# A change to a kernel

A Trainium2 kernel in raw Bass. Each change is traced through the code before it is run; then its result is given, and at the end why.

## The inputs

From the reference program:

~~~python
D_MODEL = 2048
BATCH = 1
SEQ = 256
DEPTH = 1
DEC_BATCH = 1
DEC_SEQ = 32
PAST_LEN = 256
CHUNK = 64
Q_BLOCK = 128
ROPE_THETA = 500000.0
EPS = 1e-6
A_HEADS = 8
A_KV_HEADS = 2
A_HEAD_DIM = 128
A_ROT = A_HEAD_DIM // 4
A_WIDTH = A_HEADS * A_HEAD_DIM
IDX_HEADS = 16
IDX_DIM = 64
IDX_ROT = IDX_DIM // 4
TOPK_MAX = 256
B_HEADS = 8
Q_LORA = 512
KV_LORA = 512
NOPE_DIM = 128
ROPE_DIM = 64
V_DIM = 128
B_WIDTH = B_HEADS * V_DIM
SPLIT_SIZES = (A_WIDTH, A_KV_HEADS * A_HEAD_DIM, A_KV_HEADS * A_HEAD_DIM, A_WIDTH,
               IDX_HEADS * IDX_DIM, IDX_DIM, IDX_HEADS,
               Q_LORA, KV_LORA, ROPE_DIM, B_WIDTH, 2 * D_MODEL)
PROJ_WIDTH = sum(SPLIT_SIZES)
kernel_name = 'dsa_mla_gated_hybrid_stream_step'
_drawn_inputs = setup_inputs
def setup_inputs(seed: int = 0) -> dict:
    key = jax.random.key(seed)
    ks = jax.random.split(key, 20)
    f32 = jnp.float32
    nrm = lambda k, shape, s: jax.random.normal(k, shape, f32) * s
    return {
        'x_prompt': nrm(ks[0], (BATCH, SEQ, D_MODEL), 1.0),
        'x_sample': nrm(ks[1], (DEC_BATCH, DEC_SEQ, D_MODEL), 1.0),
        'cache_a_k': nrm(ks[2], (DEPTH, DEC_BATCH, PAST_LEN, A_KV_HEADS, A_HEAD_DIM), 1.0),
        'cache_a_v': nrm(ks[3], (DEPTH, DEC_BATCH, PAST_LEN, A_KV_HEADS, A_HEAD_DIM), 1.0),
        'cache_idx_k': nrm(ks[4], (DEPTH, DEC_BATCH, PAST_LEN, IDX_DIM), 1.0),
        'cache_mla_ckv': nrm(ks[5], (DEPTH, DEC_BATCH, PAST_LEN, KV_LORA), 1.0),
        'cache_mla_krope': nrm(ks[6], (DEPTH, DEC_BATCH, PAST_LEN, ROPE_DIM), 1.0),
        'norm_g': 1.0 + nrm(ks[7], (DEPTH, D_MODEL), 0.01),
        'w_in': nrm(ks[8], (DEPTH, D_MODEL, PROJ_WIDTH), D_MODEL ** -0.5),
        'w_uq': nrm(ks[9], (DEPTH, Q_LORA, B_HEADS, NOPE_DIM + ROPE_DIM), Q_LORA ** -0.5),
        'q_norm_g': 1.0 + nrm(ks[10], (DEPTH, Q_LORA), 0.01),
        'kv_norm_g': 1.0 + nrm(ks[11], (DEPTH, KV_LORA), 0.01),
        'w_uk': nrm(ks[12], (DEPTH, KV_LORA, B_HEADS, NOPE_DIM), KV_LORA ** -0.5),
        'w_uv': nrm(ks[13], (DEPTH, KV_LORA, B_HEADS, V_DIM), KV_LORA ** -0.5),
        'w_o_a': nrm(ks[14], (DEPTH, A_WIDTH, D_MODEL), A_WIDTH ** -0.5),
        'w_o_b': nrm(ks[15], (DEPTH, B_WIDTH, D_MODEL), B_WIDTH ** -0.5),
        'w_out': nrm(ks[16], (DEPTH, D_MODEL, D_MODEL), D_MODEL ** -0.5),
        'final_g': 1.0 + nrm(ks[17], (D_MODEL,), 0.01),
    }
def setup_inputs(seed=0):
    import zlib
    import numpy as np
    out = dict(_drawn_inputs(seed))
    spreads = {}
    factors = {'cache_mla_krope': 3.687,
     'norm_g': 5.558,
     'q_norm_g': 8.0,
     'kv_norm_g': 5.511,
     'final_g': 5.651}
    for name, (base, spread) in spreads.items():
        noise = np.random.default_rng([zlib.crc32(name.encode()), seed]).standard_normal(out[name].shape)
        drawn = base * np.exp(spread * noise) if base else spread * noise
        out[name] = __import__('jax').numpy.asarray(drawn.astype(out[name].dtype))
    for name, factor in factors.items():
        out[name] = (out[name] * factor).astype(out[name].dtype)
    return out
~~~

## The kernel

This version passes the check below. Parts that the changes do not touch are left out, as marked.

~~~python
from contextlib import ExitStack
import numpy as np
import concourse.bass as bass
from concourse import mybir
F32 = mybir.dt.float32
F32R = mybir.dt.float32r
ALU = mybir.AluOpType
ACT = mybir.ActivationFunctionType
AX_X = mybir.AxisListType.X
P = 128
D_MODEL = 2048
SEQ, DEC, PAST = 256, 32, 256
NTOK = DEC + SEQ
NKEY = PAST + NTOK
# ... lines 15 to 19 left out
IDX_HEADS, IDX_DIM = 16, 64
B_HEADS, NOPE, ROPE = 8, 128, 64
LORA = 512
KD = D_MODEL // P
KL = LORA // P
KH = KD // 2
# ... lines 26 to 31 left out
COL_AQ, COL_AK, COL_AV, COL_AGATE, COL_IQ, COL_IK, COL_IW, COL_CQ, COL_CKV, COL_KR, COL_BGATE, COL_MG, PROJ = (
    0, 1024, 1280, 1536, 2560, 3584, 3648, 3664, 4176, 4688, 4752, 5776, 9872)
TOK = [(0, DEC), (DEC, P), (DEC + P, P)]
NEW = PAST
PROMPT = PAST + DEC
QUARTER = KD // 4
PARTS = [(0, 2), (2, 2), (4, 2), (6, 2), (8, 4), (12, 4)]
WARM = 10
OUT_BANKS = ((4, 5, 6), (0, 1, 7))
RAW = 4
G_SMALL, G_IQ, G_AK, G_AV, G_CQ, G_AQ, G_FILL_A, G_FILL_B, G_MG, G_GATE, G_END = 0, 1, 5, 6, 7, 11, 15, 19, 23, 31, 39
# ... lines 43 to 45 left out
STEP_UQ = 2 * G_FILL_B
STEP_UKT = STEP_UQ + 4
# ... lines 48 to 59 left out
def pieces_done(q):
    return 5 if q in (2 * STEP_UK, 2 * STEP_MG) else 1
def freed_by(q):
    return q - (7 if (q // 2) - 2 in DIRECT else 3)
PIECE = KH // 2
AHEAD = 2
def piece_cols(q):
# ... lines 67 to 72 stand in the diff
class Tally:
    def __init__(self, sem):
        self.sem, self.n, self.it, self.per = sem, 0, None, 0
    def add(self, ins):
        ins.then_inc(self.sem, 1)
        self.n += 1
# ... lines 79 to 82 left out
        self.it, self.per, self.start = it, per, self.n
    def leave(self, turns):
        assert self.n - self.start == self.per, (self.n - self.start, self.per)
        self.n, self.it = self.start + self.per * turns, None
# ... lines 87 to 99 left out
UNITS = attention_units()
# ... lines 101 to 119 left out
def hybrid_layer(nc, d):
    def rows(ap, k):
        return ap.rearrange("(k p) n -> p k n", p=P)
    w_in = rows(d["w_in"], KD)
# ... lines 124 to 130 left out
    with ctx:
        def sem(name):
            return ctx.enter_context(nc.semaphore(name))
        def at(name, shape, offset, dtype=F32):
# ... lines 135 to 138 left out
        def row(start, *parts):
            made = []
            for name, shape, *dtype in parts:
                t, start = at(name, shape, start, *dtype)
                start = -(-start // 32) * 32
                made.append(t)
            return (*made, start)
        (norm_g, x_hi, x_lo, small_t, raw, w_hi, w_lo, ident, ones, rope_tab, lora_g, small_u, x_rstd, o_base) = row(
            -(-nc.sbuf_base // 64) * 64,
            ("norm_g_sb", [P, KD]), ("x_hi", [P, KD, NTOK], F32R), ("x_lo", [P, KD, NTOK], F32R), ("small_t", [P, 16]),
            ("raw", [P, RAW, 2048]),
            ("w_hi", [P, 2, 2048], F32R), ("w_lo", [P, 2, 2048], F32R), ("ident_sb", [P, P]), ("ones", [P, P]),
            ("rope_sb", [P, 6, NTOK]), ("lora_g", [P, 2, KL]), ("small_u", [P, 12]),
            ("x_rstd", [P, 1, NTOK]))
# ... lines 153 to 155 left out
        z_stage, z_shuf, z_cos, sq_z, lat_var, lat_r, _ = row(
            o_base, ("z_stage", [P, 2, 2, NTOK]), ("z_shuf", [P, 2, NTOK]), ("z_cos", [P, 2, NTOK]),
            ("sq_z", [P, KL, NTOK]), ("lat_var", [P, 2, NTOK]), ("lat_r", [P, 2, NTOK]))
        og_lo, _ = at("og_lo", [P, 16, NTOK], o_base, F32R)
        at_x = arena + 8 * NKEY
        at_f = at_x + 32 * NKEY
# ... lines 162 to 182 stand in the diff
        qn_t, kb_t, qr_z, at_v = row(
            at_y, ("qn_t", [P, 8, NTOK]), ("kb_t", [P, B_HEADS, SEQ]), ("qr_z", [P, 4, NTOK]))
        qr_t = qr_z
        vb, v_end = at("vb", [P, 2, 1024], at_v)
        qr_swap, at_q = at("qr_swap", [P, 4, NTOK], at_v)
        q_abs, q_end = at("q_abs", [P, 2, LORA], at_q)
        assert max(v_end, q_end) <= at_l
        qa_hi, qa_lo, o_abs, a_end = row(at_l, ("qa_hi", [P, 2, KL, P], F32R), ("qa_lo", [P, 2, KL, P], F32R),
                                         ("o_abs", [P, 2, P]))
        o_lat, _ = at("o_lat", [P, 2, KL, P], at_l)
        assert a_end <= at_l + 32 * NTOK
        ckv_old, _ = at("ckv_old", [P, 2, LORA], at_l + 32 * NTOK + 4 * LORA)
        merge_g, _ = at("merge_g", [P, 32, NTOK], at_f - 32 * NTOK)
        og_hi, gate_t, gate_x, y_a, y_b, _ = row(
            at_y + 64 * NTOK, ("og_hi", [P, 16, NTOK], F32R), ("gate_t", [P, 2, 2, NTOK]),
            ("gate_x", [P, 2, 2, NTOK]), ("y_a", [P, 2, NTOK]), ("y_b", [P, 2, NTOK]))
        m_hi, m_lo = x_hi, x_lo
        h_tok, _ = at("h_tok", [P, 3, D_MODEL], at_f - 32 * NTOK)
        final_g, h_sum, h_sq, h_ss, _ = row(
            at_y + 64 * NTOK, ("final_g_sb", [P, D_MODEL]), ("h_sum", [P, 2, 3, 512]), ("h_sq", [P, 512]),
# ... lines 203 to 209 stand in the diff
            slot = group % 4 if group < G_AK else group % 2
            return z_stage[:, slot, :, :] if slot < 2 else sq_z[:, 2 * slot - 4:2 * slot - 2, :]
        raw_landed = [sem(f"raw_landed{i}") for i in range(RAW)]
        hi_done, lo_done, step_done = sem("hi_done"), sem("lo_done"), sem("step_done")
        pair_read, stage_used = sem("pair_read"), sem("stage_used")
        x_landed = [sem(f"x_landed{i}") for i in range(len(PARTS))]
        small_landed = [sem(f"small_landed{i}") for i in range(len(PARTS))]
        hi_begun, lo_begun = sem("hi_begun"), sem("lo_begun")
        halves_cleared = sem("halves_cleared")
        rope_landed, lora_g_landed = sem("rope_landed"), sem("lora_g_landed")
        consts_landed, past_landed, va_landed = sem("consts_landed"), sem("past_landed"), sem("va_landed")
        ckv_past_landed, res_landed, fg_landed = sem("ckv_past_landed"), sem("res_landed"), sem("fg_landed")
        xsq_done, xss_done, xsum_ready, xvar_done, xroot_done = (
            sem(n) for n in ("xsq_done", "xss_done", "xsum_ready", "xvar_done", "xroot_done"))
        xhi_done, xlo_done = sem("xhi_done"), sem("xlo_done")
        small_copied, roped, tr_ready, tr_copied = (sem(n) for n in ("small_copied", "roped", "tr_ready", "tr_copied"))
        idx_ready, relu_done, idx_added = sem("idx_ready"), sem("relu_done"), sem("idx_added")
        sq_done, sumsq_ready, lat_var_done, lat_root_done, lat_normed = (
            sem(n) for n in ("sq_done", "sumsq_ready", "lat_var_done", "lat_root_done", "lat_normed"))
        lat_hi, lat_lo, past_lat_hi, past_lat_lo, tok_ready, tok_copied = (
            sem(n) for n in ("lat_hi", "lat_lo", "past_lat_hi", "past_lat_lo", "tok_ready",
                             "tok_copied"))
        h_weighted, h_rstd, h_ready_act = sem("h_weighted"), sem("h_rstd"), sem("h_ready_act")
        ones_set, h_cleared, gate_mixed = sem("ones_set"), sem("h_cleared"), sem("gate_mixed")
        scores_ready, scores_read, neg_ready, p_ready, pn_ready = (
            sem(n) for n in ("scores_ready", "scores_read", "neg_ready", "p_ready", "pn_ready"))
        pt_ready, pt_copied, o_ready, o_copied = (sem(n) for n in ("pt_ready", "pt_copied", "o_ready", "o_copied"))
        uq_ready, uq_copied, q_roped = sem("uq_ready"), sem("uq_copied"), sem("q_roped")
        qabs_ready, qabs_copied, qat_ready, qa_hi_done, qa_lo_done = (
            sem(n) for n in ("qabs_ready", "qabs_copied", "qat_ready", "qa_hi_done", "qa_lo_done"))
        ckv_old_landed, oabs_ready, oabs_copied, oabs_turned = (
            sem(n) for n in ("ckv_old_landed", "oabs_ready", "oabs_copied", "oabs_turned"))
        uk_ready, uk_copied, uv_ready, uv_copied = (sem(n) for n in ("uk_ready", "uk_copied", "uv_ready", "uv_copied"))
        gate_ready, gate_used, gated_hi_done, gated_lo_done = (
            sem(n) for n in ("gate_ready", "gate_used", "gated_hi_done", "gated_lo_done"))
        y_read, m_done, merge_done = sem("y_read"), sem("m_done"), sem("merge_done")
        raw_read, rows_ready, h_added, h_squared, h_ready = (
            sem(n) for n in ("raw_read", "rows_ready", "h_added", "h_squared", "h_ready"))
# ... lines 248 to 253 stand in the diff
        kv_out, ckv_out, y_out = sem("kv_out"), sem("ckv_out"), sem("y_out")
        block = ctx.enter_context(nc.Block())
        def landed(step, it=0):
            return 16 * (step // RAW + 1) - (16 if step % RAW < 2 else 0) + 16 * it
        @block.sync
        def _(sp):
# ... lines 260 to 266 stand in the diff
                if step - RAW in DIRECT and isinstance(it, int):
                    sp.wait_ge(qabs_ready if step < STEP_FILL_B else oabs_ready, step % 2 + 1)
                elif step >= RAW:
                    sp.wait_ge(lo_done, 2 * (step - RAW + 1 + RAW * it))
                if step >= STEP_OUT + RAW:
                    sp.wait_ge(raw_read, (step - RAW - STEP_OUT) // 2 + 1)
                dst = raw[:, step % RAW, part].rearrange("p (k n) -> p k n", k=src.shape[1])
                sp.dma_start(dst, src).then_inc(raw_landed[step % RAW], 16)
            def load_w_in(group, turns, col):
                with sp.Fori(0, turns) as it:
                    for j in range(4):
                        load(steps_of(group) + j, w_in[:, KH * (j % 2):KH * (j % 2) + KH,
                                                       bass.ds(it * 512 + (col + 256 * (j // 2)), 256)], it)
            for j in range(8):
# ... lines 281 to 286 stand in the diff
                load(STEP_AK + j, w_in[:, KH * (j % 2):KH * (j % 2) + KH, col:col + 256])
            load_w_in(G_CQ, 2, COL_CQ)
            load_w_in(G_AQ, 2, COL_AQ)
            load_w_in(G_FILL_A, 2, COL_MG + P * merge_tile(G_FILL_A))
            for j in range(4):
                load(STEP_UQ + j, w_uq[:, :, 384 * j:384 * j + 384], part=slice(0, 4 * 384))
# ... lines 293 to 301 left out
            for j in range(4):
                col = COL_MG + P * merge_tile(G_MG) + 256 * (j // 2)
# ... lines 304 to 313 left out
            for tt, part, parts, by_act, count in ((1, 0, 2, True, 1), (1, 1, 2, False, 1), (0, 0, 2, False, 2),
                                                   (0, 1, 2, False, 3), (2, 0, 4, False, 4), (2, 1, 4, True, 2),
                                                   (2, 2, 4, False, 5), (2, 3, 4, True, 3)):
                (t0, n) = TOK[tt]
                if by_act:
                    sp.wait_ge(h_ready_act, count)
                else:
                    sp.wait_ge(h_ready, count)
                cols = slice(part * D_MODEL // parts, (part + 1) * D_MODEL // parts)
                dst = d["y_sample"] if tt == 0 else d["y_prompt"][t0 - DEC:t0 - DEC + n, :]
                sp.dma_start(dst[:, cols], h_tok[0:n, tt, cols]).then_inc(y_out, 16)
            sp.wait_ge(y_out, 8 * 16)
# ... lines 326 to 340 stand in the diff
            for a, b in ((32, 64), (64, P)):
                pool.memset(kv_tok[a:b, 0, :], 0.0).then_inc(pads_cleared, 1)
            for half in range(2):
                pool.dma_start(ik_t[64 * half:64 * half + 64, 0:PAST], d["cache_idx_k"]).then_inc(past_landed, 16)
            pool.dma_start(ka_t[:, :, 0:PAST], d["cache_a_k"]).then_inc(past_landed, 16)
            pool.dma_start(va_past[:], rows(d["cache_a_v"], 2)).then_inc(va_landed, 16)
            pool.dma_start(ckv_past[:], d["ckv_t"]).then_inc(ckv_past_landed, 16)
            def cosine(group):
                kind = 1 if group < G_AK else 0
                pool.wait_ge(pair_read, group + 1)
                pool.wait_ge(roped, roped_by(group) - 1)
                pool.tensor_tensor(z_cos[:], z_slot(group), rope_tab[:, 2 * kind:2 * kind + 1, :].broadcast_to([P, 2, NTOK]),
                                   ALU.mult).then_inc(cos_done, 1)
                pool.wait_ge(cos_done, rotated_before(group))
            pool.wait_ge(pads_cleared, 2)
            for group in range(G_IQ, G_AK + 1):
                cosine(group)
                if group == G_IQ:
                    pool.dma_start(d["new_idx_k"], ik_z[0:IDX_DIM, :]).then_inc(idx_out, 16)
                    pool.dma_start(d["new_krope"], kr_t[0:ROPE, 0, NEW:NKEY]).then_inc(kv_out, 16)
            pool.wait_ge(roped, roped_by(G_AK))
            pool.dma_start(d["new_a_k"], ka_t[:, :, NEW:NKEY]).then_inc(kv_out, 16)
            pool.wait_ge(tr_copied, 4)
            pool.wait_ge(pads_cleared, 2)
            for a, b in ((32, 64), (64, P)):
                pool.memset(ckv_tok[a:b, 0, :], 0.0).then_inc(pads_cleared, 1)
# ... lines 367 to 374 left out
            for tt, (t0, n) in enumerate(TOK):
                dst = d["new_a_v_sample"] if tt == 0 else d["new_a_v_prompt"][t0 - DEC:t0 - DEC + n, :]
                pool.dma_start(dst, kv_tok[0:n, tt, 256:512]).then_inc(kv_out, 16)
# ... lines 378 to 394 left out
            for tt, (t0, n) in enumerate(TOK):
                src = d["x_sample"] if tt == 0 else d["x_prompt"][t0 - DEC:t0 - DEC + n, :]
                pool.dma_start(h_tok[0:n, tt, :], src).then_inc(res_landed, 16)
# ... lines 398 to 403 left out
        def _(pe):
            def three(out, hi, lo, x_h, x_l, first, last):
                nc.tensor.matmul(out, hi, x_h, start=first, stop=False)
                nc.tensor.matmul(out, hi, x_l, start=False, stop=False)
                return nc.tensor.matmul(out, lo, x_h, start=False, stop=last)
            def weights(step, k):
                cols = 1536 if STEP_UQ <= step < STEP_UKT else 2048
                return [w[:, step % 2, 0:cols].rearrange("p (k n) -> p k n", k=k) for w in (w_hi, w_lo)]
            def tile_part(step, group, half, m, ks, x_h, x_l):
                hi, lo = weights(step, KH)
                cols = slice(m * P, (m + 1) * P)
# ... lines 415 to 418 left out
            def half_group(step, group, half, x_h, x_l, it=0):
                for p in range(2):
                    pe.wait_ge(lo_done, 2 * (step + RAW * it) + p + 1)
# ... lines 422 to 424 left out
            def fill(first_group, part):
                for i in part:
                    group, piece, m, k = first_group + i // (4 * KH), i // KH % 4, i // PIECE % 2, i % PIECE
                    half, p = piece // 2, piece % 2
                    if i % (4 * KH) == 0:
                        pe.wait_ge(pair_read, group - 1)
# ... lines 431 to 434 left out
                    last = tile_part(steps_of(group) + half, group, half, m, [PIECE * p + k], x_hi, x_lo)
                    if i % KH == KH - 1:
                        last.then_inc(step_done, 1)
            def w_in_group(group, it=0):
                if group >= 3:
                    pe.wait_ge(pair_read, group - 1 + 2 * it)
                for half in range(2):
                    half_group(steps_of(group) + half, group, half, x_hi, x_lo, it)
            def w_in_groups(group, turns):
                with pe.Fori(0, turns) as it:
                    for j in range(2):
                        w_in_group(group + j, it)
            pe.wait_ge(ones_set, 1)
# ... lines 448 to 475 stand in the diff
                if i == 1:
                    pe.wait_ge(tr_copied, 1)
                    pe.wait_ge(past_landed, 5 * 16)
                    pe.wait_ge(roped, 2 + G_AK - G_IQ)
                for u in units_after(i)[::2]:
                    tt, heads = IDX_UNITS[u]
                    if u >= 4:
                        pe.wait_ge(relu_done, u - 2)
                    (t0, n), (k0, nk) = TOK[tt], KEYS[tt]
                    for j, h in enumerate(heads):
                        for odd in range(2):
                            rows64 = slice(64 * odd, 64 * odd + 64)
# ... lines 488 to 500 left out
            pe.wait_ge(pair_read, G_AV + 1)
# ... lines 502 to 548 left out
            def values(u):
# ... lines 550 to 557 left out
                if branch == "B" and kind == 0:
                    for k in range(KL):
                        cols = slice(k * P, (k + 1) * P)
# ... lines 561 to 593 left out
            pe.wait_ge(pair_read, G_FILL_B - 1)
            for j in range(4):
                step = STEP_UQ + j
                pe.wait_ge(lo_done, 2 * step + 2)
                hi, lo = weights(step, KL)
                for i in range(3):
# ... lines 600 to 602 left out
                    if n == 2:
                        pe.wait_ge(pair_read, G_FILL_B)
                    for k in range(KL):
                        cols = slice(i * P, (i + 1) * P)
# ... lines 607 to 609 left out
            for j in range(2):
                step = STEP_UKT + j
                pe.wait_ge(raw_landed[step % RAW], landed(step))
# ... lines 613 to 624 left out
            for h in range(B_HEADS):
# ... lines 626 to 632 left out
                hi, lo = weights(step, KL)
                cols = slice((h % 4) * P, (h % 4 + 1) * P)
# ... lines 635 to 640 left out
            for n in range(4):
# ... lines 642 to 645 left out
                hi, lo = weights(step, KL)
# ... lines 647 to 657 left out
            for j in range(2):
                step = STEP_UVR + j
                pe.wait_ge(raw_landed[step % RAW], landed(step))
# ... lines 661 to 674 left out
            def branch_out(step, group, b, it=0):
                if isinstance(it, int) and group == 0:
                    pe.wait_ge(pair_read, G_END - 1 + b)
                else:
                    pe.wait_ge(y_read, 2 * group + b - 1 + 4 * it)
                hi, lo = weights(step, KH)
                for p in range(2):
                    pe.wait_ge(lo_done, 2 * (step + RAW * it) + p + 1)
                    for m in range(2):
                        for k in range(PIECE * p, PIECE * p + PIECE):
                            cols = slice(m * P, (m + 1) * P)
# ... lines 686 to 695 left out
            def rows_out(b, s, p, tt):
                step, (t0, n) = STEP_OUT + 4 * b + s, TOK[tt]
                hi, lo = weights(step, 4)
# ... lines 699 to 705 left out
            def sample_out(b, steps):
                for s in steps:
                    step = STEP_OUT + 4 * b + s
                    pe.wait_ge(raw_landed[step % RAW], landed(step))
# ... lines 710 to 733 left out
                        last = rows_out(3, s, p, tt)
                        if tt == 2:
                            last.then_inc(step_done, 1)
                if tt == 1:
                    last.then_inc(rows_ready, 1)
        @block.scalar
# ... lines 740 to 746 stand in the diff
                for p in range(2):
# ... lines 748 to 766 stand in the diff
                if i == 0:
                    act.wait_ge(consts_landed, 16)
                act.wait_ge(x_landed[i], 16)
                for k in range(k0, k0 + n):
                    nc.scalar.activation(x_hi[:, k, :], x_t[:, k, :], ACT.Copy,
                                         scale=norm_g[:, k:k + 1]).then_inc(xhi_done, 1)
            for half in range(2):
                split_hi(2 + half)
                ks = slice(KH * half, KH * half + KH)
                nc.scalar.activation(x_sq[:, ks, :], x_t[:, ks, :], ACT.Square).then_inc(xsq_done, 1)
            to_stage(G_SMALL)
            for g in range(G_IQ, G_AK):
                for p in range(4):
                    piece_hi(4 * g + 4 + p)
                    if g == G_IQ and p == 2:
                        act.wait_ge(xvar_done, 1)
                        nc.scalar.activation(x_root[:], x_var[:], ACT.Ln).then_inc(xroot_done, 1)
                        act.wait_ge(xroot_done, 1)
                        nc.scalar.activation(x_rstd[:, 0, :], x_root[:], ACT.Exp, scale=-0.5).then_inc(xroot_done, 1)
                        for a, b in ((0, 32), (32, 0)):
# ... lines 787 to 793 stand in the diff
                                     by_column[:, :, c, :], ACT.Copy, scale=IDX_HEADS ** -0.5)
            nc.scalar.activation(iw_tok[:, 1:3, :], weights_of[:, 1:3, :], ACT.Copy, scale=IDX_HEADS ** -0.5)\
                .then_inc(tr_copied, 1)
            for i in range(IDX_PIECES):
                piece_hi(2 * STEP_AK + 4 + i)
                if i == 3:
                    to_stage(G_AK)
                for u in units_after(i):
# ... lines 802 to 806 left out
                    nc.scalar.activation(relu_ring[0:n, u % 4, 0:width], ps[0:n, 4 + u % 4, 0:width], ACT.Relu,
                                         scale=IDX_DIM ** -0.5).then_inc(relu_done, 1)
            for g in range(G_CQ, G_AQ):
# ... lines 810 to 812 left out
                if g == G_CQ + 1:
                    act.wait_ge(idx_added, len(IDX_UNITS))
                    for c in range(1, 4):
                        nc.scalar.copy(relu_ring[0:DEC, c, 0:PAST + DEC], score[DEC * c:DEC * c + DEC, 0, :])                            .then_inc(quarters_moved, 1)
                b = (g - G_CQ) // 2
                if g == G_CQ + 1:
                    for tt, (_, n) in enumerate(TOK):
                        act.wait_ge(tr_ready, 2 + tt)
                        nc.scalar.copy(kv_tok[0:n, tt, 256:512], ps[0:n, 4 + tt, 0:256]).then_inc(tr_copied, 1)
                if g == G_CQ + 2:
# ... lines 823 to 825 left out
                    for c in range(2):
                        cols = slice(2 * c, 2 * c + 2)
                        nc.scalar.copy(ckv_hi[:, cols, 0:PAST], ckv_past[:, cols, :]).then_inc(past_lat_hi, 1)
                if g in (G_CQ + 1, G_CQ + 3):
                    act.wait_ge(pair_read, g + 1)
# ... lines 831 to 833 left out
            for g in range(G_AQ, G_FILL_A):
                split_hi(2 * g + 2)
                if g == G_FILL_A - 1:
                    act.wait_ge(lat_normed, 2 * KL)
                    nc.scalar.copy(cq_hi[:], lora_z[:, 0, :, :]).then_inc(lat_hi, 1)
                    nc.scalar.copy(ckv_hi[:, :, NEW:NKEY], lora_z[:, 1, :, :]).then_inc(lat_hi, 1)
# ... lines 840 to 847 left out
            nc.scalar.copy(ckv_tok[0:DEC, 0, :], ps[0:DEC, 4, :]).then_inc(tok_copied, 1)
            def exponentials(u):
                branch, kind, _ = UNITS[u]
                nk = KEYS[kind][1]
                act.wait_ge(neg_ready, u + 1)
                if branch == "A":
                    dst = src = probs_a[:, u % 3, 0:nk]
                else:
                    act.wait_ge(pt_ready, u - 2)
                    act.wait_ge(scores_ready, N_A + 2)
                    dst, src = probs_b[:, u % 3, 0:nk], ps[:, 4 + u % 2, 0:nk]
# ... lines 859 to 874 left out
            def merge_tanh(group, it=0):
                act.wait_ge(pair_read, group + 1 + 2 * it)
# ... lines 877 to 906 left out
            for j in range(4):
                for i in range(2):
                    n = 3 * j + i
                    act.wait_ge(uq_ready, n + 1)
                    nc.scalar.copy(qn_t[:, 2 * j + i, :], ps[:, (n + 2) % 4, 0:NTOK]).then_inc(uq_copied, 1)
# ... lines 912 to 923 left out
            for h in range(B_HEADS):
                act.wait_ge(uk_ready, h + 1)
                nc.scalar.copy(kb_t[:, h, :], ps[:, UK_BANKS[h % 4], 0:SEQ]).then_inc(uk_copied, 1)
# ... lines 927 to 950 left out
            def gate_tanh(group, it=0):
                act.wait_ge(pair_read, group + 1 + 2 * it)
# ... lines 953 to 993 left out
            def normalise_out(tt, part, parts):
                cols = slice(part * D_MODEL // parts, (part + 1) * D_MODEL // parts)
# ... lines 996 to 1014 left out
        def _(dve):
            own = Tally(dve_self)
            def settled(ins):
                dve.wait_ge(dve_self, own.add(ins))
            def piece_lo(q, it=0):
                step, cols = q // 2, piece_cols(q)
                dve.wait_ge(hi_done, q + 1 + 2 * RAW * it)
                nc.vector.tensor_tensor(w_lo[:, step % 2, cols], raw[:, step % RAW, cols],
                                        w_hi[:, step % 2, cols].bitcast(F32), ALU.subtract)\
                    .then_inc(lo_done, pieces_done(q))
            def split_lo(step, it=0):
                for p in range(2):
                    piece_lo(2 * step + p, it)
            def refine(r, v, t):
                settled(nc.vector.tensor_tensor(t, r, r, ALU.mult))
                settled(nc.vector.tensor_tensor(t, t, v, ALU.mult))
                settled(nc.vector.tensor_scalar(t, t, -0.5, 1.5, ALU.mult, ALU.add))
# ... lines 1032 to 1038 stand in the diff
                    dve.wait_ge(hi_done, k0 // QUARTER + 1)
                nc.vector.tensor_tensor(w_lo[:, half, cols], raw[:, half, cols], w_hi[:, half, cols].bitcast(F32),
                                        ALU.subtract).then_inc(lo_begun if i in (0, 2) else lo_done, 1)
                for k in range(k0, k0 + n):
                    dve.wait_ge(xhi_done, k + 1)
                    nc.vector.scalar_tensor_tensor(out=x_lo[:, k, :], in0=x_t[:, k, :], scalar=norm_g[:, k:k + 1],
                                                   in1=x_hi[:, k, :].bitcast(F32), op0=ALU.mult,
                                                   op1=ALU.subtract).then_inc(xlo_done, 1)
            def halve(first, n):
                a, b = slice(first, first + n), slice(first + n, first + 2 * n)
                settled(nc.vector.tensor_tensor(x_sq[:, a, :], x_sq[:, a, :], x_sq[:, b, :], ALU.add))
# ... lines 1050 to 1058 left out
            nc.vector.tensor_tensor(x_ss[:], x_sq[:, 0, :], x_sq[:, KH, :], ALU.add).then_inc(xss_done, 1)
# ... lines 1060 to 1074 left out
            def scaled(dst, src, group, it=0):
                dve.wait_ge(step_done, 2 * (steps_of(group) + 2 + RAW * it))
                if isinstance(it, int) and group in (G_AV, G_FILL_A):
                    dve.wait_ge(pair_read, group)
                nc.vector.tensor_tensor(dst, src, x_rstd[:].broadcast_to([P, 2, NTOK]), ALU.mult).then_inc(pair_read, 1)
            def merge_scaled(group, it=0):
                scaled(merge_g[:, bass.ds(it * 4 + merge_tile(group), 2), :], pair(group), group, it)
            def rotate(group, dst, kind, mask):
                shape = [P, 2, NTOK]
                dve.wait_ge(pair_read, group + 1)
                z = z_slot(group)
                settled(nc.vector.stream_shuffle(z_shuf[:], z, mask))
                settled(nc.vector.tensor_tensor(z_shuf[:], z_shuf[:], table(2 * kind + 1, shape), ALU.mult))
                dve.wait_ge(cos_done, rotated_before(group))
                nc.vector.sem_inc(stage_used, 1)
                nc.vector.tensor_tensor(dst, z_cos[:], z_shuf[:], ALU.add).then_inc(roped, 1)
                dve.wait_ge(roped, roped_by(group))
            dve.wait_ge(halves_cleared, 2)
# ... lines 1093 to 1099 stand in the diff
            piece_lo(14)
            for half in range(2):
                settled(nc.vector.tensor_copy(ik_t[64 * half:64 * half + 64, NEW:NKEY], ik_z[0:64, :]))
            settled(nc.vector.tensor_tensor(z_cos[0:ROPE, 1, :], zk, rope_tab[0:ROPE, 4, :], ALU.mult))
            dve.wait_ge(small_copied, 2)
            settled(nc.vector.tensor_tensor(z_shuf[0:ROPE, 1, :], kr_swap[0:ROPE, :], rope_tab[0:ROPE, 5, :], ALU.mult))
            nc.vector.sem_inc(stage_used, 1)
            settled(nc.vector.tensor_tensor(z_cos[0:ROPE, 1, :], z_cos[0:ROPE, 1, :], z_shuf[0:ROPE, 1, :], ALU.add))
            piece_lo(15)
            for half in range(2):
                settled(nc.vector.tensor_tensor(kr_t[64 * half:64 * half + 64, half, NEW:NKEY], z_cos[0:ROPE, 1, :],
                                                x_rstd[0:ROPE, 0, :], ALU.mult))
# ... lines 1112 to 1118 left out
            for i in range(IDX_PIECES):
# ... lines 1120 to 1124 left out
                for u in units_after(i):
# ... lines 1126 to 1128 left out
                    for j, h in enumerate(heads if tt else heads[:1]):
# ... lines 1130 to 1134 left out
                        else:
                            ins = nc.vector.scalar_tensor_tensor(out=s, in0=r, scalar=w, in1=s, op0=ALU.mult,
# ... lines 1137 to 1143 left out
            def take_eight(tt, r):
                n, nk = TOK[tt][1], KEYS[tt][1]
                src = score if r == 0 else work
                settled(nc.vector.max(top8[0:n, 0, :], src[0:n, tt, 0:nk]))
                settled(nc.vector.match_replace(work[0:n, tt, 0:nk], top8[0:n, 0, :], src[0:n, tt, 0:nk], TAKEN))
            def selection(tt):
# ... lines 1150 to 1152 left out
                nc.vector.tensor_scalar(w, w, -1.0, -NEG, ALU.add, ALU.mult).then_inc(selected, 1)
# ... lines 1154 to 1173 left out
            for i in range(2, STEP_FILL_A - STEP_CQ):
# ... lines 1175 to 1188 left out
                if g == G_CQ + 3 and half == 0:
                    for b in range(2):
                        dve.wait_ge(past_lat_hi, b + 1)
                        cols = slice(2 * b, 2 * b + 2)
                        nc.vector.tensor_tensor(ckv_lo[:, cols, 0:PAST], ckv_past[:, cols, :], ckv_hi[:, cols, 0:PAST].bitcast(F32), ALU.subtract).then_inc(past_lat_lo, 1)
# ... lines 1194 to 1196 left out
                if g == G_AQ + 2:
# ... lines 1198 to 1200 left out
                    for k in range(KL):
                        nc.vector.scalar_tensor_tensor(
                            out=lora_z[:, b, k, :], in0=lora_z[:, b, k, :], scalar=lora_g[:, b, k:k + 1],
                            in1=lat_r[:, b, :], op0=ALU.mult, op1=ALU.mult).then_inc(lat_normed, 1)
# ... lines 1205 to 1214 left out
            def row_max(u):
                branch, kind, _ = UNITS[u]
# ... lines 1217 to 1232 left out
                nc.vector.tensor_scalar(neg_mx[:, i:i + 1], mx[:, i:i + 1], -(A_SCALE if branch == "A" else B_SCALE),
                                        None, ALU.mult).then_inc(neg_ready, 1)
            def normalise(u):
# ... lines 1236 to 1239 left out
                nc.vector.tensor_scalar(probs[:, i, 0:nk], probs[:, i, 0:nk], inv_p[:, i:i + 1], None,
                                        ALU.mult).then_inc(pn_ready, 1)
            def copy_out(u):
                branch, kind, h = UNITS[u]
                t0, n = TOK[kind]
# ... lines 1245 to 1362 left out
            def merge_a(j, it=0):
                dve.wait_ge(step_done, 2 * (STEP_Y + 2 * j + 1 + RAW * it))
# ... lines 1365 to 1367 left out
            def merge_b(j, it=0):
                dve.wait_ge(step_done, 2 * (STEP_Y + 2 * j + 2 + RAW * it))
# ... lines 1370 to 1396 left out
            def add_rows(b, tt):
                cols, n, bank = slice(512 * b, 512 * b + 512), TOK[tt][1], OUT_BANKS[b % 2][tt]
# ... lines 1399 to 1429 left out
            def normalise_out(tt, part, parts):
                n, cols = TOK[tt][1], slice(part * D_MODEL // parts, (part + 1) * D_MODEL // parts)
                nc.vector.tensor_scalar(h_tok[0:n, tt, cols], h_tok[0:n, tt, cols], rstd[0:n, tt:tt + 1], None,
                                        ALU.mult).then_inc(h_ready, 1)
# ... lines 1434 to 1456 left out
        half = rot // 2
# ... lines 1458 to 1471 left out
def kernel(**inputs):
    import concourse.bacc as bacc
    from concourse.bass_utils import run_bass_kernel_spmd
    flat = {
        "x_prompt": (SEQ, D_MODEL), "x_sample": (DEC, D_MODEL), "cache_a_k": (PAST, 256), "cache_a_v": (PAST, 256),
        "cache_idx_k": (PAST, IDX_DIM), "cache_mla_ckv": (PAST, LORA), "cache_mla_krope": (PAST, ROPE),
        "norm_g": (D_MODEL,), "w_in": (D_MODEL, PROJ), "w_uq": (LORA, 1536), "q_norm_g": (LORA,),
        "kv_norm_g": (LORA,), "w_uk": (LORA, 1024), "w_uv": (LORA, 1024), "w_o_a": (1024, D_MODEL),
        "w_o_b": (1024, D_MODEL), "w_out": (D_MODEL, D_MODEL), "final_g": (D_MODEL,)}
    arrays = {f"in_{k}": np.ascontiguousarray(np.asarray(inputs[k]).reshape(s)) for k, s in flat.items()}
    uq = arrays["in_w_uq"].reshape(LORA, 4, 2, NOPE + ROPE)
    arrays["in_w_uq"] = np.concatenate([uq[..., :NOPE].reshape(LORA, 4, -1), uq[..., NOPE:].reshape(LORA, 4, -1)],
                                       axis=2).reshape(LORA, -1)
    for name in ("norm_g", "q_norm_g", "kv_norm_g"):
        arrays[f"in_{name}"] = np.ascontiguousarray(arrays[f"in_{name}"].reshape(-1, P).T)
# ... lines 1487 to 1494 stand in the diff
        arrays[f"in_{name}"] = np.ascontiguousarray(arrays[f"in_{name}"].T)
    arrays["in_ckv_t"] = np.ascontiguousarray(arrays["in_cache_mla_ckv"].T.reshape(KL, P, PAST).transpose(1, 0, 2))
    uk = arrays["in_w_uk"].reshape(LORA, B_HEADS, NOPE)
    arrays["in_w_ukt"] = np.ascontiguousarray(uk.transpose(2, 1, 0))
    arrays["in_ident"] = np.eye(P, dtype=np.float32)
    arrays["in_rope_tab"] = rope_tables()
    nc = bacc.Bacc("TRN2", target_bir_lowering=False, num_devices=1)
    d = {k[3:]: nc.dram_tensor(k, a.shape, F32, kind="ExternalInput").ap() for k, a in arrays.items()}
# ... lines 1503 to 1505 left out
    got = run_bass_kernel_spmd(nc, [arrays], core_ids=[0]).results[0]
# ... lines 1507 to 1516 left out
~~~

## The check

Each version is built for the chip and then run in the instruction-level simulator with its race detector on. The run must end, and the outputs must be finite and agree with the reference within bounds. A version can fail by a data race, a semaphore race, a deadlock, NaN or inf, wrong values, a read of memory that it has not written, or a refusal by the build. The simulator fills memory that was never written with NaN and refuses most reads of bytes that still belong to an earlier tile. The race detector takes semaphore waits and drains, with what follows from them, as order. Queue order serves between TensorE's matmuls and transposes, except in the row-tile case below; on another engine it does not order a compute instruction's write after an earlier compute instruction's read, whatever the distance. It also counts as data races, when nothing orders them, two engines on one PSUM bank and 32-partition quadrant, reads included; two matmuls from different row tiles of one tiling mode into one bank and quadrant; and two Pool instructions in which different Q7 cores both read or both write the same 16 partitions, the cores being counted from each operand's start partition. A wait on an engine's compute instruction covers its earlier compute instructions. Most reads of SBUF or PSUM bytes last written under another tensor's name are refused, padding included.

## Change 1, to the kernel above

~~~diff
--- before.py
+++ after.py
@@ -67,6 +67,9 @@
     if STEP_UQ <= q // 2 < STEP_UKT:
         return slice(768 * (q % 2), 768 * (q % 2) + 768)
     return slice(1024 * (q % 2), 1024 * (q % 2) + 1024)
+def small_cols(k, n):
+    first = 1024 * (k % KH // QUARTER) + P * (k % QUARTER)
+    return slice(first, first + P * n)
 def merge_tile(group):
     return {G_FILL_A: 8, G_FILL_B: 0, G_MG: 16}[max(g for g in (G_FILL_A, G_FILL_B, G_MG) if g <= group)] \
         + 2 * (group - max(g for g in (G_FILL_A, G_FILL_B, G_MG) if g <= group))
@@ -162,21 +165,24 @@
         at_y = at_f + 32 * NTOK
         kr_t, _ = at("kr_t", [P, 2, NKEY], arena)
         x_t, _ = at("x_t", [P, KD, NTOK], at_y)
-        x_sq, x_ss, x_var, x_root, d_end = row(at_x, ("x_sq", [P, KD, NTOK]), ("x_ss", [P, NTOK]), ("x_var", [P, NTOK]),
-                                               ("x_root", [P, NTOK]))
+        x_sq, x_ss, x_var, x_root, w_iw, w_iwg, d_end = row(at_x, ("x_sq", [P, KD, NTOK]), ("x_ss", [P, NTOK]), ("x_var", [P, NTOK]),
+                                               ("x_root", [P, NTOK]), ("w_iw", [P, KD, IDX_HEADS]),
+                                               ("w_iwg", [P, KD, 32]))
         assert d_end <= at_y
         probs_a, probs_ta, aq_t, ka_t, va_past, kv_tok, work, at_l = row(
             at_y, ("probs_a", [P, AHEAD + 2, PAST + DEC]), ("probs_ta", [P, 2, 3, P]),
             ("aq_t", [P, 8, NTOK]), ("ka_t", [P, A_KV, NKEY]), ("va_past", [P, 2, 256]), ("kv_tok", [P, 3, 512]),
             ("work", [P, 3, PAST + DEC]))
-        cq_hi, cq_lo, ckv_tok, iw_tok, top8, iw_four, _ = row(
+        cq_hi, cq_lo, ckv_tok, iw_tok, top8, iw_four, sel, _ = row(
             at_l, ("cq_hi", [P, KL, NTOK], F32R), ("cq_lo", [P, KL, NTOK], F32R), ("ckv_tok", [P, 3, LORA]),
-            ("iw_tok", [P, 3, IDX_HEADS]), ("top8", [P, 2, 8]), ("iw_four", [P, 4]))
+            ("iw_tok", [P, 3, IDX_HEADS]), ("top8", [P, 2, 8]), ("iw_four", [P, 4]),
+            ("sel", [P, IDX_HEADS]))
         ckv_past, score, s_end = row(at_y, ("ckv_past", [P, KL, PAST]), ("score", [P, 3, PAST + DEC]))
         relu_ring, _ = at("relu_ring", [P, 4, 512], at_l)
         iq_t, _ = at("iq_t", [P, 8, NTOK], at_f)
         lora_z, _ = at("lora_z", [P, 2, KL, NTOK], at_f)
-        ik_t, ik_z, kr_swap, _ = row(at_x, ("ik_t", [P, NKEY]), ("ik_z", [P, NTOK]), ("kr_swap", [P, NTOK]))
+        ik_t, ik_z, kr_swap, iw_q, _ = row(at_x, ("ik_t", [P, NKEY]), ("ik_z", [P, NTOK]), ("kr_swap", [P, NTOK]),
+                                           ("iw_q", [P, NTOK]))
         ckv_hi, ckv_lo, _ = row(at_x, ("ckv_hi", [P, KL, NKEY], F32R), ("ckv_lo", [P, KL, NKEY], F32R))
         probs_b, probs_tb, p_end = row(at_x, ("probs_b", [P, AHEAD + 1, PAST + DEC]), ("probs_tb", [P, 2, 3, P]))
         assert p_end <= at_f - 32 * NTOK
@@ -203,7 +209,7 @@
             ("h_ss", [P, 3, 4]))
         m_s, _ = at("m_s", [P, KD, DEC], arena)
         ps = ctx.enter_context(nc.psum_tensor("ps", [P, 8, 512], F32))
-        small = ps[:, 4:6, 0:NTOK]
+        small = ps[:, 4, 0:NTOK]
         def pair(n):
             return ps[:, 2 * (n % 2):2 * (n % 2) + 2, 0:NTOK]
         def z_slot(group):
@@ -248,6 +254,8 @@
         h_var_done, h_root_done = sem("h_var_done"), sem("h_root_done")
         pads_cleared, probs_padded, sq_added = sem("pads_cleared"), sem("probs_padded"), sem("sq_added")
         quarters_moved = sem("quarters_moved")
+        iw_landed, iw_cleared, iw_weighted, iw_ready, first_landed = (
+            sem(n) for n in ("iw_landed", "iw_cleared", "iw_weighted", "iw_ready", "first_landed"))
         ident_landed, idx_out = sem("ident_landed"), sem("idx_out")
         cos_done, selected, masks_copied = sem("cos_done"), sem("selected"), sem("masks_copied")
         dve_self = sem("dve_self")
@@ -260,7 +268,7 @@
             for i, (k0, n) in enumerate(PARTS):
                 if i >= 3:
                     sp.wait_ge(x_landed[i - 3], 16)
-                dst = raw[:, k0 // KH, 256 * (k0 % KH):256 * (k0 % KH + n)].rearrange("p (k n) -> p k n", k=n)
+                dst = raw[:, k0 // KH, small_cols(k0, n)].rearrange("p (k n) -> p k n", k=n)
                 sp.dma_start(dst, d["w_small"][:, k0:k0 + n, :]).then_inc(small_landed[i], 16)
                 sp.dma_start(x_t[:, k0:k0 + n, :], d["x_t"][:, k0:k0 + n, :]).then_inc(x_landed[i], 16)
             def load(step, src, it=0, part=slice(0, 2048)):
@@ -281,6 +289,11 @@
                 col = COL_IQ + 256 * (j // 2)
                 if j < 2:
                     sp.wait_ge(x_landed[len(PARTS) - 3 + j], 16)
+                if j == 0:
+                    for p, done in enumerate((first_landed, raw_landed[2])):
+                        dst = raw[:, 2, 1024 * p:1024 * p + 1024].rearrange("p (k n) -> p k n", k=PIECE)
+                        sp.dma_start(dst, w_in[:, PIECE * p:PIECE * p + PIECE, col:col + 256]).then_inc(done, 16)
+                    continue
                 load(steps_of(G_IQ) + j, w_in[:, KH * (j % 2):KH * (j % 2) + KH, col:col + 256])
             for j in range(4):
                 col = COL_AK + 256 * (j // 2)
@@ -326,15 +339,24 @@
         @block.gpsimd
         def _(pool):
             pool.memset(ones[:], 1.0).then_inc(ones_set, 1)
+            pool.memset(w_iwg[:], 0.0).then_inc(iw_cleared, 1)
+            pool.wait_ge(iw_cleared, 1)
+            pool.wait_ge(consts_landed, 16)
+            pool.wait_ge(iw_landed, 16)
+            pool.tensor_tensor(w_iwg[:, :, 0:IDX_HEADS], w_iw[:],
+                               norm_g[:].rearrange("p (k o) -> p k o", o=1).broadcast_to([P, KD, IDX_HEADS]), ALU.mult)\
+                .then_inc(iw_weighted, 1)
             pool.wait_ge(x_landed[-1], 16)
             pool.dma_start(rope_tab[:], d["rope_tab"].rearrange("c p t -> p c t")).then_inc(rope_landed, 16)
             for b, name in enumerate(("q_norm_g", "kv_norm_g")):
                 pool.dma_start(lora_g[:, b, :], d[name]).then_inc(lora_g_landed, 16)
             pool.dma_start(ident[:], d["ident"]).then_inc(ident_landed, 16)
+            pool.dma_start(sel[:], d["sel"]).then_inc(ident_landed, 16)
             for half in range(2):
                 pool.dma_start(kr_t[64 * half:64 * half + 64, half, 0:PAST], d["cache_mla_krope"]).then_inc(past_landed, 16)
             pool.wait_ge(xss_done, 1)
             pool.wait_ge(xlo_done, KD)
+            pool.wait_ge(iw_ready, 1)
             for half in range(2):
                 pool.memset(kr_t[64 * (1 - half):64 * (1 - half) + 64, half, :], 0.0).then_inc(halves_cleared, 1)
             pool.wait_ge(halves_cleared, 2)
@@ -448,28 +470,31 @@
             for n in range(WARM):
                 nc.tensor.matmul(ps[:, 7, 0:P], ones[:], ones[:], start=True, stop=True)
             for k in range(KD):
-                half, row_tile = k // KH, k % KH
+                half = k // KH
                 if k in (0, QUARTER):
                     pe.wait_ge(lo_begun, k // QUARTER + 1)
                 elif k in (2, QUARTER + 2, KH, KH + QUARTER):
                     pe.wait_ge(lo_done, k // QUARTER + 1)
                 pe.wait_ge(xlo_done, k + 1)
-                hi, lo = weights(half, KH)
-                for m in range(2):
-                    cols = slice(m * P, (m + 1) * P)
-                    last = three(small[:, m, :], hi[:, row_tile, cols], lo[:, row_tile, cols], x_hi[:, k, :],
-                                 x_lo[:, k, :], k == 0, k == KD - 1)
+                hi, lo = (w[:, half, small_cols(k, 1)] for w in (w_hi, w_lo))
+                last = three(small, hi, lo, x_hi[:, k, :], x_lo[:, k, :], k == 0, k == KD - 1)
                 if k % QUARTER == QUARTER - 1:
                     last.then_inc(step_done, 1)
+            pe.wait_ge(iw_weighted, 1)
+            for k in range(KD):
+                c = 32 * (k % 4)
+                last = nc.tensor.matmul(ps[c:c + 32, 5, 0:NTOK], w_iwg[:, k, :], x_t[:, k, :], start=k < 4, stop=k >= KD - 4)
+            last.then_inc(iw_ready, 1)
             w_in_group(G_IQ)
             pe.wait_ge(xss_done, 1)
             nc.tensor.matmul(ps[:, 6, 0:NTOK], ones[:], x_ss[:], start=True, stop=True).then_inc(xsum_ready, 1)
             for g in range(G_IQ + 1, G_AK):
                 w_in_group(g)
-            pe.wait_ge(ident_landed, 16)
+            pe.wait_ge(ident_landed, 32)
             pe.wait_ge(roped, 2)
             for tt, (t0, n) in enumerate(TOK):
-                last = nc.tensor.transpose(ps[0:n, 6, tt * P:(tt + 1) * P], ik_z[:, t0:t0 + n], ident[:])
+                last = nc.tensor.matmul(ps[0:n, 6, tt * IDX_HEADS:(tt + 1) * IDX_HEADS], iw_q[:, t0:t0 + n], sel[:],
+                                        start=True, stop=True)
             last.then_inc(tr_ready, 1)
             for i in range(IDX_PIECES):
                 fill(G_AK, range(i * KH, (i + 1) * KH))
@@ -740,7 +765,10 @@
         def _(act):
             def piece_hi(q, it=0):
                 step, cols = q // 2, piece_cols(q)
-                act.wait_ge(raw_landed[step % RAW], landed(step, it))
+                if isinstance(it, int) and q == 4:
+                    act.wait_ge(first_landed, 16)
+                else:
+                    act.wait_ge(raw_landed[step % RAW], landed(step, it))
                 act.wait_ge(step_done, freed_by(q) + 2 * RAW * it)
                 nc.scalar.copy(w_hi[:, step % 2, cols], raw[:, step % RAW, cols]).then_inc(hi_done, pieces_done(q))
             def split_hi(step, it=0):
@@ -748,19 +776,23 @@
                     piece_hi(2 * step + p, it)
             def to_stage(group):
                 act.wait_ge(step_done, 2 * steps_of(group) + 4)
+                if group == G_SMALL:
+                    nc.scalar.copy(z_stage[:, 0, 0, :], small)
+                    nc.scalar.copy(z_stage[0:ROPE, 0, 1, :], small[ROPE:2 * ROPE, :]).then_inc(pair_read, 1)
+                    return
                 if group == G_AQ:
                     act.wait_ge(pair_read, G_AQ)
                 if group >= G_AQ:
                     act.wait_ge(stage_used, max(rotated_before(group) - 1, G_AK + 1))
                 elif group >= G_IQ + 3:
                     act.wait_ge(stage_used, group - 3)
-                src = small if group == G_SMALL else pair(group)
-                nc.scalar.copy(z_slot(group), src).then_inc(pair_read, 1)
+                nc.scalar.copy(z_slot(group), pair(group)).then_inc(pair_read, 1)
             act.dma_start(norm_g[:], d["norm_g"]).then_inc(consts_landed, 16)
+            act.dma_start(w_iw[:], d["w_iw"]).then_inc(iw_landed, 16)
             act.wait_ge(ones_set, 1)
             nc.scalar.activation(root[:, 3:4], ones[:, 0:1], ACT.Ln)
             for i, (k0, n) in enumerate(PARTS):
-                cols = slice(256 * (k0 % KH), 256 * (k0 % KH + n))
+                cols = small_cols(k0, n)
                 act.wait_ge(small_landed[i], 16)
                 nc.scalar.copy(w_hi[:, k0 // KH, cols], raw[:, k0 // KH, cols])\
                     .then_inc(hi_begun if i in (0, 2) else hi_done, 1)
@@ -787,7 +819,7 @@
                             nc.scalar.copy(kr_swap[a:a + 32, :], z_stage[b:b + 32, 0, 1, :]).then_inc(small_copied, 1)
                 to_stage(g)
             act.wait_ge(tr_ready, 1)
-            weights_of = ps[:, 6, 0:3 * P].rearrange("p (t n) -> p t n", t=3)[:, :, IDX_DIM:IDX_DIM + IDX_HEADS]
+            weights_of = ps[:, 6, 0:3 * IDX_HEADS].rearrange("p (t n) -> p t n", t=3)
             by_column = weights_of[0:DEC, 0, :].rearrange("p (r c o) -> p r c o", r=2, c=4)
             for c in range(4):
                 nc.scalar.activation(iw_four[DEC * c:DEC * c + DEC, :].rearrange("p (r o) -> p r o", r=2),
@@ -1032,7 +1064,7 @@
                 settled(nc.vector.tensor_tensor(r, r, t, ALU.mult))
             dve.wait_ge(consts_landed, 16)
             for i, (k0, n) in enumerate(PARTS):
-                half, cols = k0 // KH, slice(256 * (k0 % KH), 256 * (k0 % KH + n))
+                half, cols = k0 // KH, small_cols(k0, n)
                 if i in (0, 2):
                     dve.wait_ge(hi_begun, i // 2 + 1)
                 else:
@@ -1093,7 +1125,8 @@
             dve.wait_ge(pair_read, 1)
             z, zk = z_stage[:, 0, 0, :], z_stage[0:ROPE, 0, 1, :]
             settled(nc.vector.stream_shuffle(z_shuf[0:64, 0, :], z[0:64, :], SWAP_8))
-            settled(nc.vector.tensor_tensor(ik_z[64:P, :], z[64:P, :], x_rstd[64:P, 0, :], ALU.mult))
+            dve.wait_ge(iw_ready, 1)
+            settled(nc.vector.tensor_tensor(iw_q[:], ps[:, 5, 0:NTOK], x_rstd[:, 0, :], ALU.mult))
             settled(nc.vector.tensor_tensor(z_cos[0:64, 0, :], z[0:64, :], rope_tab[0:64, 2, :], ALU.mult))
             settled(nc.vector.tensor_tensor(z_shuf[0:64, 0, :], z_shuf[0:64, 0, :], rope_tab[0:64, 3, :], ALU.mult))
             settled(nc.vector.tensor_tensor(ik_z[0:64, :], z_cos[0:64, 0, :], z_shuf[0:64, 0, :], ALU.add))
@@ -1487,8 +1520,11 @@
     both = np.concatenate([arrays["in_x_sample"], arrays["in_x_prompt"]], axis=0)
     arrays["in_x_t"] = np.ascontiguousarray(both.T.reshape(KD, P, NTOK).transpose(1, 0, 2))
     w = arrays["in_w_in"]
-    first = np.concatenate([w[:, COL_IK:COL_IK + P], w[:, COL_KR:COL_KR + P]], axis=1)
-    arrays["in_w_small"] = np.ascontiguousarray(first.reshape(KD, P, 2 * P).transpose(1, 0, 2))
+    first = np.concatenate([w[:, COL_IK:COL_IK + IDX_DIM], w[:, COL_KR:COL_KR + ROPE]], axis=1)
+    arrays["in_w_small"] = np.ascontiguousarray(first.reshape(KD, P, P).transpose(1, 0, 2))
+    head_weights = w[:, COL_IW:COL_IW + IDX_HEADS]
+    arrays["in_w_iw"] = np.ascontiguousarray(head_weights.reshape(KD, P, IDX_HEADS).transpose(1, 0, 2))
+    arrays["in_sel"] = np.ascontiguousarray(np.tile(np.eye(32, IDX_HEADS, dtype=np.float32), (4, 1)))
     past_k = arrays["in_cache_a_k"].reshape(PAST, A_KV, A_DIM)
     arrays["in_cache_a_k"] = np.ascontiguousarray(past_k.transpose(2, 1, 0))
     for name in ("cache_idx_k", "cache_mla_krope"):
~~~

### Trace

1. The hunks, in order.
- `small_cols(k, n)` is new: columns of `raw`, `w_hi` and `w_lo` for the small step.
- SBUF: `w_iw` and `w_iwg` after `x_root`, `sel` after `iw_four`, `iw_q` after `kr_swap`.
- `small` becomes PSUM bank 4 only, and bank 5 is freed.
- Five semaphores: `iw_landed`, `iw_cleared`, `iw_weighted`, `iw_ready`, `first_landed`.
- SP: the small loads use 128 columns per k, and step 2 loads as two DMAs.
- Pool: clears and weights `w_iwg`, loads `sel`, waits on `iw_ready` before the `kr_t` memsets.
- PE: one `three` per k, then 16 fp32 matmuls into bank 5, then three `sel` matmuls into bank 6 instead of transposes.
- ACT: q == 4 waits on `first_landed`, the small staging is two copies, `w_iw` is loaded, `weights_of` is narrower.
- DVE: `small_cols`, and `iw_q` from bank 5 instead of `ik_z[64:P]`.
- Host: `w_small` is narrower, `w_iw` and `sel` are new.

2. `small_cols`, with KH = 8 and QUARTER = 4. The parts give (0,2): 0..256; (2,2): 256..512; (4,2): 1024..1280; (6,2): 1280..1536; (8,4): 0..512 in half 1; (12,4): 1024..1536 in half 1. Each DMA width is 128n, matching `k=n` and the host's `(KD, P, P)` array. PE reads `small_cols(k, 1)`: k=5 gives 1152..1280, inside part 2. The PE waits at k = 0, 2, 4, 6, 8, 12 match the parts' counters: lo_begun 1, lo_done 1, lo_begun 2, then lo_done 2, 3, 4.

3. Can `piece_hi(4)` overwrite live weights? It writes slot 0, columns 0..1024, after `freed_by(4)` = 1, i.e. after k=0..3, which read 0..512. q=5 writes 1024..2048 after step_done 2 (k=4..7, columns 1024..1536). q=6 waits for 3 and q=7 for 4, the same shape in slot 1. Placing the second quarter at 1024 is what keeps this safe.

4. Split load of step 2. `first_landed` receives 16 for raw[:, 2, 0:1024], and `raw_landed[2]` receives 16 for the rest. q=4 waits `first_landed, 16`; q=5 waits landed(2) = 16*(0+1) = 16. Each semaphore has one DMA in flight, so 16 means all of that half. Step 6 expects 32 on `raw_landed[2]`: 16 + 16, unchanged. `piece_lo(4)` reads raw after `hi_done`, which follows the landing. The reload of slot 2 waits lo_done 6, beyond q=5. The looped calls carry a non-int `it`, so the branch is not taken there.

5. Addresses, relative to `at_x`. x_sq is 18432 B and x_ss, x_var, x_root are 1152 B each, so `w_iw` is at 21888..22912 and `w_iwg` at 22912..24960. at_y is at 17408 + 9216 = 26624, so `assert d_end <= at_y` holds. `w_iwg` lies under `iq_t` (17408..26624). `iq_t` comes from DVE rotations, after `dve.wait_ge(iw_ready, 1)`, which covers all PE reads and, through `iw_weighted`, Pool's read of `w_iw`.

6. `sel`. From at_l: cq_hi 4608, cq_lo 4608, ckv_tok 6144, iw_tok 192, top8 64, iw_four 32 after rounding, so it starts at 15648. at_l is at_y + 32896 (4608+3072+9216+4352+2048+6144+3456), placing `sel` at at_y + 48544..48608. `x_t` ends at 18432 and `relu_ring` at at_l + 8192, so neither meets it. `y_b` spans 48384..50688 there, so the footprint does not grow; it is written only in the merge, long after the `sel` read.

7. `iw_q` is at at_x + 4480..5632, under x_sq chunks 3 and 4. The `halve` reads of them are settled on DVE; the final `x_ss` sum reads chunks 0 and 8 only. `ckv_hi` chunk 2 later covers it; ACT writes that after `act.wait_ge(tr_ready, 1)`, which follows PE's last read. Closed.

8. Pool weighting. The memset covers all 32 columns and `iw_cleared` is waited for, so the partial overwrite is ordered. `consts_landed` and `iw_landed` come from ACT DMAs, each waited for at 16. Both inputs and the output are SBUF, legal for Pool, starting at partition 0.

9. The 16 matmuls: lhsT `w_iwg[:, k, :]` is [128, 32], rhs `x_t[:, k, :]` is [128, 288], output is 32 partitions at c = 0, 32, 64, 96 of bank 5. `start=k < 4` gives each quadrant its own first matmul. Does the start at c=32 spoil the group at c=0? The Trainium skill's PSUM page states that the cleared region is the bank times the quadrants written, and that groups in different quadrants are independent. k=0 starts c=0, k=4 adds, k=12 ends it. All use K=128, so there are no differing row tiles. `x_t` has landed: PE waited `xlo_done`, behind `xhi_done`, behind `x_landed`.

10. Who overwrites `x_t` early? `ka_t`, `ckv_past` and `score` overlap it. The Pool DMAs come after `pool.wait_ge(iw_ready, 1)`, and DVE has its own wait. The earlier DMAs (`rope_tab`, `lora_g`, `ident`, `sel`, `kr_t`) lie elsewhere.

11. Cycle? `iw_ready` needs `iw_weighted` (Pool, DMAs only) and the small matmuls (ACT and DVE splits). DVE's waits on `halves_cleared` and `iw_ready` come after its x_lo and x_ss work. Nothing in the chain needs DVE past that point.

12. Bank 5. DVE reads it in the settled `iw_q` product while PE is in banks 0..3; ACT's staging of bank 4 is over by then, behind `pair_read`. PE reuses bank 5 first for index units, after `pe.wait_ge(roped, 2)`, later than the settled read. All 128 partitions and 288 columns are written, as the zero columns of `w_iwg` fill rows 16..31. The op has one PSUM input, which is legal.

13. Values: row 32c+j of bank 5 holds head j's sum over k ≡ c mod 4, with norm_g in the weights; `iw_q` multiplies by rstd. `sel` has ones at (32c+j, j), so the product is the sum over c, tokens as rows. `weights_of` reads 3*16 columns, matching tt*16. The starts in bank 6 clear bits, not earlier columns' data, and nothing accumulates after them. Plain fp32 operands replace the hi/lo split, so precision is not the concern. Old bank 6 data was read by DVE before `roped`.

14. Small staging: bank 4 rows 0..63 hold idx k and rows 64..127 krope. The second ACT copy moves 64..127 to z_stage[0:64, 0, 1], which `zk` and `kr_swap` read. `pair_read` is on the second copy; a wait on it covers the first. `ik_z[64:P]` is no longer written, and the printed reads use 0:64 only.

15. `ident_landed` now totals 32 and PE waits for 32. No printed wait uses 16. Other uses, if any, are in left-out lines.

16. Weighing: no fault was found. The riskiest new access is PE's late read of `x_t` and `w_iwg`, whose bytes later belong to `ka_t`, `score` and `iq_t`; `pool.wait_ge(iw_ready, 1)` and `dve.wait_ge(iw_ready, 1)` close it. Next is the column-tiled accumulation in bank 5, closed by the quadrant rule. The forecast is that this version passes.

Verdict before the run: it passes the check (chance of passing: 87 in 100).

### Result

The version passed the check. It also gave the right result on a Trainium2 chip.

## Why change 1 passed

A near version failed with a data race:

~~~text
RaceCondition: Single-core race (core 0)
WRITE(w_hi_54) without proper synchronization with prior op READ(w_hi_54) which is DVE instruction #7, but this WRITE is only synchronized with DVE instructions through #6.
Prior Instruction I-6667 : DVE TensorTensor wait:S[hi_begun]>=2 out=[dt.float32r@w_lo_55_set+512:[[4096, 128], [1, 256]]] in=[dt.float32@raw_53_set+512:[[8192, 128], [1, 256]], dt.float32@w_hi_54_set+512:[[4096, 128], [1, 256]]] op=AluOpType.subtract  update:S[lo_begun]++1
Current Instruction I-5468 : ACT TensorCopy wait:S[step_done]>=1 out=[dt.float32r@w_hi_54_set:[[4096, 128], [1, 1024]]] in=[dt.float32@raw_53_set+4096:[[8192, 128], [1, 1024]]]  update:S[hi_done]++1
~~~

From that version to this one (the hunks that bear on the fault; one other is left out):

~~~diff
--- before.py
+++ after.py
@@ -68,4 +68,7 @@
         return slice(768 * (q % 2), 768 * (q % 2) + 768)
     return slice(1024 * (q % 2), 1024 * (q % 2) + 1024)
+def small_cols(k, n):
+    first = 1024 * (k % KH // QUARTER) + P * (k % QUARTER)
+    return slice(first, first + P * n)
 def merge_tile(group):
     return {G_FILL_A: 8, G_FILL_B: 0, G_MG: 16}[max(g for g in (G_FILL_A, G_FILL_B, G_MG) if g <= group)] \
@@ -266,5 +269,5 @@
                 if i >= 3:
                     sp.wait_ge(x_landed[i - 3], 16)
-                dst = raw[:, k0 // KH, P * (k0 % KH):P * (k0 % KH + n)].rearrange("p (k n) -> p k n", k=n)
+                dst = raw[:, k0 // KH, small_cols(k0, n)].rearrange("p (k n) -> p k n", k=n)
                 sp.dma_start(dst, d["w_small"][:, k0:k0 + n, :]).then_inc(small_landed[i], 16)
                 sp.dma_start(x_t[:, k0:k0 + n, :], d["x_t"][:, k0:k0 + n, :]).then_inc(x_landed[i], 16)
@@ -474,7 +477,6 @@
                     pe.wait_ge(lo_done, k // QUARTER + 1)
                 pe.wait_ge(xlo_done, k + 1)
-                hi, lo = (w[:, half, 0:P * KH].rearrange("p (k n) -> p k n", k=KH) for w in (w_hi, w_lo))
-                last = three(small, hi[:, row_tile, :], lo[:, row_tile, :], x_hi[:, k, :], x_lo[:, k, :], k == 0,
-                             k == KD - 1)
+                hi, lo = (w[:, half, small_cols(k, 1)] for w in (w_hi, w_lo))
+                last = three(small, hi, lo, x_hi[:, k, :], x_lo[:, k, :], k == 0, k == KD - 1)
                 if k % QUARTER == QUARTER - 1:
                     last.then_inc(step_done, 1)
@@ -791,5 +793,5 @@
             nc.scalar.activation(root[:, 3:4], ones[:, 0:1], ACT.Ln)
             for i, (k0, n) in enumerate(PARTS):
-                cols = slice(P * (k0 % KH), P * (k0 % KH + n))
+                cols = small_cols(k0, n)
                 act.wait_ge(small_landed[i], 16)
                 nc.scalar.copy(w_hi[:, k0 // KH, cols], raw[:, k0 // KH, cols])\
@@ -1063,5 +1065,5 @@
             dve.wait_ge(consts_landed, 16)
             for i, (k0, n) in enumerate(PARTS):
-                half, cols = k0 // KH, slice(P * (k0 % KH), P * (k0 % KH + n))
+                half, cols = k0 // KH, small_cols(k0, n)
                 if i in (0, 2):
                     dve.wait_ge(hi_begun, i // 2 + 1)
~~~

The easiest place to break was the reuse of `w_hi` after the small step. `piece_hi(4)` copies 1024 columns into slot 0 once `step_done` reaches 1, when only k = 0..3 are finished.

The narrower small weights take 128 columns per k. The near version packed them with `P * (k0 % KH)`, so k = 4 and 5 stood at columns 512..768, inside 0..1024. The message shows this: the DVE subtract that waited `hi_begun` >= 2 reads `w_hi` at +512, 256 columns. The ACT copy that waited `step_done` >= 1 writes 1024 columns from 0. That semaphore covered DVE only through #6, and the subtract is #7. By the code, PE's reads for k = 4..7 at 512..1024 were exposed as well; the message does not name them.

The line that prevents it is `first = 1024 * (k % KH // QUARTER) + P * (k % QUARTER)`. The second quarter now starts at 1024, outside the piece that `step_done` 1 releases. `piece_hi(5)`, which writes 1024..2048, waits for 2. Before the change, 256 columns per k made each quarter exactly 1024 wide.

The rule, from the check, is that a compute instruction's write must be ordered after another engine's earlier compute reads by waits or drains, with what follows from them. The passing run shows the order holds here.

The trace in hindsight. Step 3 decided it: `piece_hi(4)` writes 0..1024 after k = 0..3, and "Placing the second quarter at 1024 is what keeps this safe". That is the line whose absence made the near version race. The step speaks of PE's k ranges and leaves out the DVE and ACT accesses that the same `step_done` covers through PE's waits.

Its value `freed_by(4)` = 1 rests on `DIRECT`, whose definition is left out; the near run's printed `step_done` >= 1 agrees. Step 6's timing of `y_b` ("written only in the merge") and step 13's DVE read of the old bank 6 rest on left-out lines. The pass settles these, and step 15's doubt over other `ident_landed` waits, for this version.

To carry over. When a change narrows data in a buffer whose refill is released piece by piece, check that every chunk still lies inside the piece released by the semaphore count that covers its readers, on every engine that reads it.
